# Final layer norm of the second token block split over Vector, Scalar and GpSimd, and coarser load pieces for the first HGRN weight unit

A Trainium2 kernel in raw Bass, reviewed for correctness before it was run.

## The reference

~~~python
import math
import jax
import jax.numpy as jnp
from jax import lax
import numpy as np
D_MODEL = 2048
BATCH = 1
SEQ = 256
DEPTH = 1
ALPHA = (2.0 * DEPTH) ** 0.25
BETA = (8.0 * DEPTH) ** -0.25
LN_EPS = 1e-5
RMS_EPS = 1e-6
HG_DK = 128
HG_DV = 128
HG_HEADS = D_MODEL // 128
HG_WIDTH = HG_HEADS * HG_DK
HG_CHUNK = 64
AT_DH = 128
AT_HEADS = D_MODEL // 128
AT_WIDTH = AT_HEADS * AT_DH
KV_RANK = D_MODEL // 8
IDX_HEADS = 16
IDX_DIM = 128
TOPK_MAX = 256
Q_BLOCK = 128
REL_BUCKETS = 32
REL_MAX_DIST = 128
MEM_LEN = 256
MEM_HEADS = 4
MEM_DH = D_MODEL // MEM_HEADS
PEER_HEADS = 8
PEER_NKEYS = 128
PEER_N = PEER_NKEYS * PEER_NKEYS
PEER_DKEY = 256
PEER_TOPK = 16
PEER_BLOCK = 128
IN_SIZES = (HG_WIDTH, HG_WIDTH, HG_WIDTH, HG_WIDTH, AT_WIDTH, KV_RANK, IDX_HEADS * IDX_DIM, IDX_DIM, IDX_HEADS, D_MODEL, D_MODEL)
IN_COLS = sum(IN_SIZES)
kernel_name = 'hgrn2_dsa_peer_gated_hybrid'
def layer_norm(x, g, b):
    xf = x.astype(jnp.float32)
    mu = jnp.mean(xf, axis=-1, keepdims=True)
    var = jnp.mean(jnp.square(xf - mu), axis=-1, keepdims=True)
    return ((xf - mu) * lax.rsqrt(var + LN_EPS) * g + b).astype(x.dtype)
def rms_norm(x, g):
    xf = x.astype(jnp.float32)
    return (xf * lax.rsqrt(jnp.mean(xf * xf, axis=-1, keepdims=True) + RMS_EPS) * g).astype(x.dtype)
def split_columns(t, sizes):
    idx, acc = [], 0
    for s in sizes[:-1]:
        acc += s
        idx.append(acc)
    return jnp.split(t, idx, axis=-1)
def t5_bucket(dist):
    max_exact = REL_BUCKETS // 2
    d = jnp.maximum(dist, 0)
    large = max_exact + (jnp.log(jnp.maximum(d, 1).astype(jnp.float32) / max_exact)
                         / math.log(REL_MAX_DIST / max_exact) * (REL_BUCKETS - max_exact)).astype(jnp.int32)
    large = jnp.minimum(large, REL_BUCKETS - 1)
    return jnp.where(d < max_exact, d, large)
def hgrn2_branch(q, f_raw, i, g_out, lb, norm_g):
    B, S, _ = q.shape
    C = HG_CHUNK
    N = S // C
    f = lb + (1.0 - lb) * jax.nn.sigmoid(f_raw.astype(jnp.float32))
    log_f = jnp.log(f)
    k = 1.0 - f
    def heads(t, d):
        return t.astype(jnp.float32).reshape(B, N, C, HG_HEADS, d).transpose(0, 3, 1, 2, 4)
    qh, kh, vh, gl = heads(q, HG_DK), heads(k, HG_DK), heads(i, HG_DV), heads(log_f, HG_DK)
    G = jnp.cumsum(gl, axis=3)
    G_last = G[:, :, :, -1:, :]
    G_ref = G[:, :, :, C // 2 - 1:C // 2, :]
    a = jnp.einsum('bhnik,bhnjk->bhnij', qh * jnp.exp(G - G_ref), kh * jnp.exp(G_ref - G))
    a = jnp.where(jnp.tril(jnp.ones((C, C), dtype=bool)), a, 0.0)
    o_intra = jnp.einsum('bhnij,bhnjv->bhniv', a, vh)
    q_dec = qh * jnp.exp(G)
    k_dec = kh * jnp.exp(G_last - G)
    chunk_decay = jnp.exp(G_last[:, :, :, 0, :])
    def step(state, xs):
        qd, kd, vc, dec = xs
        o = jnp.einsum('bhik,bhkv->bhiv', qd, state)
        state = dec[..., None] * state + jnp.einsum('bhjk,bhjv->bhkv', kd, vc)
        return state, o
    s0 = jnp.zeros((B, HG_HEADS, HG_DK, HG_DV), jnp.float32)
    mv = lambda t: jnp.moveaxis(t, 2, 0)
    _, o_inter = lax.scan(step, s0, (mv(q_dec), mv(k_dec), mv(vh), mv(chunk_decay)))
    o = o_intra + jnp.moveaxis(o_inter, 0, 2)
    o = o.transpose(0, 2, 3, 1, 4).reshape(B, S, HG_HEADS, HG_DV)
    o = rms_norm(o, norm_g.reshape(HG_HEADS, HG_DV).astype(jnp.float32))
    o = o.reshape(B, S, HG_WIDTH) * jax.nn.silu(g_out.astype(jnp.float32))
    return o.astype(q.dtype)
def dsa_branch(q, ckv, iq, ik, iw, kv_norm_g, ik_norm_g, ik_norm_b, w_uk, w_uv, rel_bias):
    B, S, _ = q.shape
    K = min(TOPK_MAX, S // 4)
    nb = S // Q_BLOCK
    ckv = rms_norm(ckv, kv_norm_g)
    ik = layer_norm(ik, ik_norm_g, ik_norm_b)
    q = q.reshape(B, S, AT_HEADS, AT_DH)
    q_lat = jnp.einsum('bshd,hrd->bshr', q, w_uk) * AT_DH ** -0.5
    iq = iq.reshape(B, S, IDX_HEADS, IDX_DIM)
    iw = iw * IDX_HEADS ** -0.5
    key_pos = jnp.arange(S, dtype=jnp.int32)
    def blocks(t):
        return jnp.moveaxis(t.reshape(B, nb, Q_BLOCK, *t.shape[2:]), 1, 0)
    def one_block(args):
        q_lat_b, iq_b, iw_b, start = args
        t_pos = start + jnp.arange(Q_BLOCK, dtype=jnp.int32)
        s_idx = jnp.einsum('bqhd,bsd->bqhs', iq_b, ik) * IDX_DIM ** -0.5
        score = jnp.einsum('bqhs,bqh->bqs', jax.nn.relu(s_idx), iw_b).astype(jnp.float32)
        score = jnp.where(key_pos[None, :] <= t_pos[:, None], score, -jnp.inf)
        _, sel = lax.top_k(score, K)
        valid = sel <= t_pos[None, :, None]
        c_sel = jax.vmap(lambda c, idx: c[idx])(ckv, sel)
        logits = jnp.einsum('bqhr,bqkr->bqhk', q_lat_b, c_sel).astype(jnp.float32)
        bias = rel_bias[t5_bucket(t_pos[None, :, None] - sel)]
        logits = logits + jnp.moveaxis(bias, -1, 2).astype(jnp.float32)
        logits = jnp.where(valid[:, :, None, :], logits, -jnp.inf)
        p = jax.nn.softmax(logits, axis=-1).astype(c_sel.dtype)
        o_lat = jnp.einsum('bqhk,bqkr->bqhr', p, c_sel)
        return jnp.einsum('bqhr,hrd->bqhd', o_lat, w_uv)
    starts = jnp.arange(nb, dtype=jnp.int32) * Q_BLOCK
    o = lax.map(one_block, (blocks(q_lat), blocks(iq), blocks(iw), starts))
    return jnp.moveaxis(o, 0, 1).reshape(B, S, AT_WIDTH)
def memory_cross_attention(x, mem, w_q, w_k, w_v, w_o):
    B, S, D = x.shape
    M = mem.shape[1]
    q = (x @ w_q).reshape(B, S, MEM_HEADS, MEM_DH)
    k = (mem @ w_k).reshape(B, M, MEM_HEADS, MEM_DH)
    v = (mem @ w_v).reshape(B, M, MEM_HEADS, MEM_DH)
    logits = jnp.einsum('bshd,bmhd->bhsm', q, k).astype(jnp.float32) * MEM_DH ** -0.5
    p = jax.nn.softmax(logits, axis=-1).astype(v.dtype)
    o = jnp.einsum('bhsm,bmhd->bshd', p, v).reshape(B, S, D)
    return o @ w_o
def peer_ffn(x, w_query, sub_keys, expert_u, expert_v):
    B, S, D = x.shape
    T = B * S
    xt = x.reshape(T, D)
    q = (xt @ w_query).reshape(T, PEER_HEADS, 2, PEER_DKEY // 2)
    s = jnp.einsum('thpd,hpnd->thpn', q, sub_keys).astype(jnp.float32)
    v_half, i_half = lax.top_k(s, PEER_TOPK)
    cand = v_half[:, :, 0, :, None] + v_half[:, :, 1, None, :]
    cand_idx = i_half[:, :, 0, :, None] * PEER_NKEYS + i_half[:, :, 1, None, :]
    top_s, top_pos = lax.top_k(cand.reshape(T, PEER_HEADS, -1), PEER_TOPK)
    experts = jnp.take_along_axis(cand_idx.reshape(T, PEER_HEADS, -1), top_pos, axis=-1)
    gate = jax.nn.softmax(top_s, axis=-1).astype(x.dtype)
    E = PEER_HEADS * PEER_TOPK
    nb = T // PEER_BLOCK
    def one_block(args):
        xb, eb, gb = args
        h = jax.nn.gelu(jnp.einsum('td,ted->te', xb, expert_u[eb]), approximate=False)
        return jnp.einsum('te,ted->td', gb * h, expert_v[eb])
    y = lax.map(one_block, (xt.reshape(nb, PEER_BLOCK, D), experts.reshape(nb, PEER_BLOCK, E),
                            gate.reshape(nb, PEER_BLOCK, E)))
    return y.reshape(B, S, D)
def setup_inputs(seed: int = 0) -> dict:
    key = jax.random.key(seed)
    ks = jax.random.split(key, 32)
    L, D = DEPTH, D_MODEL
    nrm = lambda k, shape, s: jax.random.normal(k, shape, jnp.float32) * s
    return {
        'x': nrm(ks[0], (BATCH, SEQ, D), 1.0),
        'mem': nrm(ks[1], (BATCH, MEM_LEN, D), 1.0),
        'w_in': nrm(ks[2], (L, D, IN_COLS), D ** -0.5),
        'lb_logits': nrm(ks[3], (L + 1, HG_WIDTH), 0.1),
        'hg_norm_g': 1.0 + nrm(ks[4], (L, HG_WIDTH), 0.02),
        'kv_norm_g': 1.0 + nrm(ks[5], (L, KV_RANK), 0.02),
        'ik_norm_g': 1.0 + nrm(ks[6], (L, IDX_DIM), 0.02),
        'ik_norm_b': nrm(ks[7], (L, IDX_DIM), 0.02),
        'w_uk': nrm(ks[8], (L, AT_HEADS, KV_RANK, AT_DH), KV_RANK ** -0.5),
        'w_uv': nrm(ks[9], (L, AT_HEADS, KV_RANK, AT_DH), KV_RANK ** -0.5 * BETA),
        'rel_bias': nrm(ks[10], (REL_BUCKETS, AT_HEADS), 0.5),
        'w_branch_a': nrm(ks[11], (L, HG_WIDTH, D), HG_WIDTH ** -0.5 * BETA),
        'w_branch_b': nrm(ks[12], (L, AT_WIDTH, D), AT_WIDTH ** -0.5 * BETA),
        'w_mix_out': nrm(ks[13], (L, D, D), D ** -0.5 * BETA),
        'ln1_g': 1.0 + nrm(ks[14], (L, D), 0.02),
        'ln1_b': nrm(ks[15], (L, D), 0.02),
        'w_cq': nrm(ks[16], (L, D, D), D ** -0.5),
        'w_ck': nrm(ks[17], (L, D, D), D ** -0.5),
        'w_cv': nrm(ks[18], (L, D, D), D ** -0.5 * BETA),
        'w_co': nrm(ks[19], (L, D, D), D ** -0.5 * BETA),
        'ln2_g': 1.0 + nrm(ks[20], (L, D), 0.02),
        'ln2_b': nrm(ks[21], (L, D), 0.02),
        'w_pq': nrm(ks[22], (L, D, PEER_HEADS * PEER_DKEY), D ** -0.5),
        'peer_keys': nrm(ks[23], (L, PEER_HEADS, 2, PEER_NKEYS, PEER_DKEY // 2), (PEER_DKEY // 2) ** -0.5),
        'peer_u': nrm(ks[24], (L, PEER_N, D), D ** -0.5),
        'peer_v': nrm(ks[25], (L, PEER_N, D), BETA),
        'ln3_g': 1.0 + nrm(ks[26], (L, D), 0.02),
        'ln3_b': nrm(ks[27], (L, D), 0.02),
    }
def reference(x, mem, w_in, lb_logits, hg_norm_g, kv_norm_g, ik_norm_g, ik_norm_b, w_uk, w_uv,
              rel_bias, w_branch_a, w_branch_b, w_mix_out, ln1_g, ln1_b, w_cq, w_ck, w_cv, w_co,
              ln2_g, ln2_b, w_pq, peer_keys, peer_u, peer_v, ln3_g, ln3_b):
    lower_bounds = jnp.cumsum(jax.nn.softmax(lb_logits.astype(jnp.float32), axis=0), axis=0)
    h = x
    for l in range(DEPTH):
        proj = h @ w_in[l]
        hq, hf, hi, hg, aq, ackv, aiq, aik, aiw, gate_a, gate_b = split_columns(proj, IN_SIZES)
        ya = hgrn2_branch(hq, hf, hi, hg, lower_bounds[l], hg_norm_g[l]) @ w_branch_a[l]
        yb = dsa_branch(aq, ackv, aiq, aik, aiw, kv_norm_g[l], ik_norm_g[l], ik_norm_b[l],
                        w_uk[l], w_uv[l], rel_bias) @ w_branch_b[l]
        mix = (jax.nn.sigmoid(gate_a) * ya + jax.nn.sigmoid(gate_b) * yb) @ w_mix_out[l]
        h = layer_norm(ALPHA * h + mix, ln1_g[l], ln1_b[l])
        ca = memory_cross_attention(h, mem, w_cq[l], w_ck[l], w_cv[l], w_co[l])
        h = layer_norm(ALPHA * h + ca, ln2_g[l], ln2_b[l])
        ff = peer_ffn(h, w_pq[l], peer_keys[l], peer_u[l], peer_v[l])
        h = layer_norm(ALPHA * h + ff, ln3_g[l], ln3_b[l])
    return h
_drawn_inputs = setup_inputs
def setup_inputs(seed=0):
    import zlib
    import numpy as np
    out = dict(_drawn_inputs(seed))
    spreads = {}
    factors = {'hg_norm_g': 5.447,
     'kv_norm_g': 8.0,
     'ik_norm_g': 5.139,
     'ik_norm_b': 6.561,
     'ln3_g': 2.897,
     'ln3_b': 2.826}
    for name, (base, spread) in spreads.items():
        noise = np.random.default_rng([zlib.crc32(name.encode()), seed]).standard_normal(out[name].shape)
        drawn = base * np.exp(spread * noise) if base else spread * noise
        out[name] = jnp.asarray(drawn.astype(out[name].dtype))
    for name, factor in factors.items():
        out[name] = (out[name] * factor).astype(out[name].dtype)
    return out
~~~

## The kernel before

This version passed the check below.

Parts that the change does not touch are left out, as marked.

~~~python
import math
from contextlib import ExitStack
import numpy as np
import concourse.bass as bass
from concourse import mybir
F32 = mybir.dt.float32
U32 = mybir.dt.uint32
ALU = mybir.AluOpType
ACT = mybir.ActivationFunctionType
AX = mybir.AxisListType
P = 128
D = 2048
SEQ = 256
TB = SEQ // P
KT = D // P
UN = 256
UPM = D // UN
DEPTH = 1
ALPHA = (2.0 * DEPTH) ** 0.25
LN_EPS = 1e-5
RMS_EPS = 1e-6
HEADS = 16
PAIRS = HEADS // 2
CHUNK = 64
NCH = SEQ // CHUNK
AT_DH = 128
IDX_DIM = 128
TOPK = min(256, SEQ // 4)
REL_BUCKETS = 32
REL_MAX_DIST = 128
MEM_HEADS = 4
MEM_DH = D // MEM_HEADS
PEER_HEADS = 8
NKEYS = 128
PK = 16
NE = PEER_HEADS * PK
BATCH = 4
BATCHES = NE // BATCH
PIECES = (0, 2, 4, 8, 12, 16)
QUARTERS = (0, 4, 8, 12, 16)
HALFWAY = (0, 8, 16)
QUADS = HEADS // 4
RING = 3
SLOTS = 6
HALF = 56
FIRST = 72
SOON = 78
GATED = 118
BEGUN = 12
HALVED = TB * NE - 4
VECTOR_AT = ((0, 64), (32, 96))
SCORES = SLOTS + 2 * RING
HG_TURNS = ((2, 2, 2, 2), (2, 2, 2, 2), (3, 3, 2, 3), (3, 3, 3, 4))
OPEN, SHUT = 46, 18
MASKED = -1e30
TAKEN = -3e38
C_HQ, C_HF, C_HI, C_HG, C_AQ = 0, D, 2 * D, 3 * D, 4 * D
C_CKV = 5 * D
C_IQ = C_CKV + 256
C_IK = C_IQ + D
IK_COLS = IDX_DIM + HEADS
C_GA = C_IK + IK_COLS
C_GB = C_GA + D
U_CKV, U_IK = 0, 1
U_HG = 2
U_CK = U_HG + 4 * PAIRS
U_IQ = U_CK + UPM
U_GA = U_IQ + UPM
U_AQ = U_GA + 2 * UPM
U_WB = U_AQ + 2 * UPM
U_MIX = U_WB + UPM
U_CV = U_MIX + UPM
U_CQ = U_CV + UPM
U_CO = U_CQ + UPM
U_PQ = U_CO + UPM
UNITS = U_PQ + UPM
SPARSE = (("AQ", 0), ("AQ", 1), ("GB", 0), ("AQ", 2), ("GB", 1), ("AQ", 3), ("GB", 2), ("GB", 3))
def sparse_unit(name, j):
    return U_AQ + 4 * j + 2 * (name == "GB")
CHUNKS = {U_GA + 8 * g + at: (g, c) for g in range(2) for c, at in enumerate((0, 1, 4, 5))}
CHUNK_KEYS = list(CHUNKS)
# ... lines 82 to 93 left out
PLACE = {key: n for n, key in enumerate(load_order())}
LOADS = len(PLACE)
ASIDE = {(0, U_PQ + 2): 0, (0, U_PQ + 3): 1}
APART = (0, U_PQ + 7)
RINGED = [key for key in load_order() if key not in ASIDE and key != APART]
RING_AT = {key: n for n, key in enumerate(RINGED)}
PIECEWISE = RINGED[:4]
def stored_at(u):
    for first, kinds, end in ((U_HG, 4, U_CK), (U_GA, 2, U_AQ), (U_AQ, 2, U_WB)):
        if first <= u < end:
            j, rest = divmod(u - first, 2 * kinds)
            return first + kinds * (2 * j + rest % 2) + rest // 2
# ... lines 106 to 132 left out
KV_AT = [[sparse_unit("AQ", 2), sparse_unit("AQ", 3), sparse_unit("GB", 2) + 1],
         [sparse_unit(name, j) + 1 for name, j in SPARSE[2:]]]
STEP = {s: n for n, s in enumerate(steps_in_order())}
# ... lines 136 to 145 left out
def arrivals():
# ... lines 147 to 153 left out
    order += [("V", SOON + n) for n in range(4)]
    done = SOON + 4
    for e in range(NE):
        order.append(("U", NE + e))
        upto = min(SOON + 4 + 4 * (e + 1) // 3, TB * NE)
        order += [("V", s) for s in range(done, upto)]
        done = upto
    order += [("V", s) for s in range(done, TB * NE)]
    return order, late
ARRIVALS, LATE = arrivals()
RING_FREE = (LATE - 2, LATE, LATE + 4)
# ... lines 165 to 178 left out
ROWS = row_buffers()
LAST_SCORES = [row for row in ARRIVALS if ROWS[row][0] == SCORES][-1]
def group(tb):
    return 4 // (tb + 1)
K_ID, K_MEAN, K_AMASK, K_RESET, K_CAUS, K_IOTA = 0, 128, 256, 384, 896, 1280
K_ALPHA = 1296
K_END = 1424
# ... lines 186 to 210 left out
def trunk_layer(nc, x_tok, x_cols, mem_cols, units, const, hits, rel_bias, lb_logits, hg_norm, ln2_cols, kv_g, ik_g, ik_b,
                w_ukv, keys_cols, ln_rows, peer_u, peer_v, rb_scratch, out):
    kc_scratch = nc.dram_tensor("kc_scratch", (P, 4096), F32, kind="Internal").ap()
    vc_scratch = nc.dram_tensor("vc_scratch", (P, 4096), F32, kind="Internal").ap()
    with ExitStack() as ctx:
        def sem(name):
            return ctx.enter_context(nc.semaphore(name))
        SIZE = 53200
        arena = ctx.enter_context(nc.sbuf_tensor("arena", [P, SIZE], F32))
# ... lines 220 to 227 left out
        W = [inside(w_ring, 4096 * s, 4096) for s in range(RING)]
        rows_area = take(SLOTS * D)
        W_aside = [inside(rows_area, 4096 * s, 4096) for s in range(2)]
        C = take(K_END)
        R_X, R_O, R_M, R_B, H0, H1, acc = (take(D) for _ in range(7))
        S = take(8192)
# ... lines 234 to 264 left out
        rows = [inside(rows_area, n * D, D) for n in range(SLOTS)] + [inside(w_ring, n * D, D) for n in range(2 * RING)] + [scores]
        fin_g, fin_b, fin_x = R_M, R_X, R_O
        sums = [acc, inside(S, 4096, D)]
        row_vectors = [[inside(S, 6656 + 512 * n, 512) for n in range(2)]] * 2 + [[inside(R_B, 512 * n, 512) for n in range(2)]]
# ... lines 269 to 286 left out
        ln_b = [inside(S, 2560 + D, D), R_B]
        spread_rows = [ln_g[1], ln_b[1], ln_g[1], ln_b[1], fin_g, fin_b]
        mem_sums = [inside(r, 1024 * n, 1024) for r in (acc, scores) for n in range(2)]
        w_sums = {"CK": [inside(rows_area, 8192 + 1024 * n, 1024) for n in range(3)],
# ... lines 291 to 304 left out
        ss, rs0, mv0, g20 = (inside(small, 96 + 2 * n, w) for n, w in enumerate((1, 1, 2, 1)))
        mv, mv3 = inside(small, 104, 2), inside(small, 106, 2)
        m8 = inside(small, 108, 8)
        nmax, esum, rec = (inside(small, 116 + 4 * n, 4) for n in range(3))
        eps_ln, eps_rms = inside(small, 128, 1), inside(small, 129, 1)
        rs, rs3 = inside(small, 130, 1), inside(small, 131, 1)
        cmax, cneg, csum, crec = (inside(small, 132 + n, 1) for n in range(4))
        ln2_g, ln2_b = inside(small, 136, KT), inside(small, 152, KT)
        warm = inside(small, 168, 1)
        g8 = inside(small, 176, 8)
        PS = ctx.enter_context(nc.psum_tensor("PS", [P, 8, 512], F32))
        PJ = [PS[:, b, :] for b in range(4)]
        B = [PS[:, 4 + b, :] for b in range(4)]
# ... lines 318 to 322 left out
        def bank_free(s):
            for name in ("CK", "CV"):
                end = STEP[0, name, UPM - 1] + 1
                if end <= s < end + 4:
                    return end if s > end else end - 1
            return s - 3
        def seven_banks(name, j):
# ... lines 330 to 370 left out
        def in_head(tb, g):
            return g * group(tb), (g + 1) * group(tb)
        w_landed = [sem(f"w_landed{s}") for s in range(RING)]
        apart_landed = sem("apart_landed")
        aside_landed = [sem(f"aside_landed{s}") for s in range(2)]
        proj_done = sem("proj_done")
        evac_done = sem("evac_done")
        act_chain, dve_chain = sem("act_chain"), sem("dve_chain")
        const_in, mem_in, row_in, rb_in, rb_out = (
            sem(n) for n in ("const_in", "mem_in", "row_in", "rb_in", "rb_out"))
        norm_rows_in = [sem(f"norm_rows_in{n}") for n in range(TB)]
        ln_in = [sem(f"ln_in{n}") for n in range(TB)]
        x_in = {k: sem(f"x_in{k}") for k in PIECES[:-1]}
        w0_in = {k: sem(f"w0_in{k}") for k in PIECES[:-2]}
        w1_in = {k: sem(f"w1_in{k}") for k in HALFWAY[:-2]}
        w2_in = {k: sem(f"w2_in{k}") for k in QUARTERS[:-2]}
        w3_in = {k: sem(f"w3_in{k}") for k in HALFWAY[:-2]}
        x1_in = sem("x1_in")
        th_in = [sem(f"th_in{n}") for n in range(2)]
        ukv_in = [sem(f"ukv_in{n}") for n in range(2)]
        xtok_in = sem("xtok_in")
        xrow_ps, xrow_sb = sem("xrow_ps"), sem("xrow_sb")
        keys_in, fin_in, out_done, ln2c_in = (sem(n) for n in ("keys_in", "fin_in", "out_done", "ln2c_in"))
        kept_out = sem("kept_out")
        kv_head_in = [sem(f"kv_head_in{n}") for n in range(2)]
        f_ready, lf_ready, g_ready, ex_ready, qk_ready = (sem(n) for n in ("f_ready", "lf_ready", "g_ready", "ex_ready", "qk_ready"))
        kd_ps, kd_sb, at_ps, at_sb, u_ps, st_sb, ot_ps, sq_sb, ms_ps, rs_sb, t2_done, gate_rd, oh_done = (
            sem(n) for n in ("kd_ps", "kd_sb", "at_ps", "at_sb", "u_ps", "st_sb", "ot_ps", "sq_sb", "ms_ps", "rs_sb",
                             "t2_done", "gate_rd", "oh_done"))
        ss_done, mv_done, rn_done, cn_done, cn_ps, cn_sb, eps_set, rb_ps, rb_sb = (
            sem(n) for n in ("ss_done", "mv_done", "rn_done", "cn_done", "cn_ps", "cn_sb", "eps_set", "rb_ps", "rb_sb"))
# ... lines 402 to 409 left out
        unit_var, ts_ps, ts_sb, tv_sb = (sem(n) for n in ("unit_var", "ts_ps", "ts_sb", "tv_sb"))
        h_final = sem("h_final")
        cl_ps, cl_rd, ce_done, cp_done, ct_ps, ct_sb, co_ps, co_sb = (
            sem(n) for n in ("cl_ps", "cl_rd", "ce_done", "cp_done", "ct_ps", "ct_sb", "co_ps", "co_sb"))
        chosen, tops_rd, gexp_done, weighed = (sem(n) for n in ("chosen", "tops_rd", "gexp_done", "weighed"))
        row_landed = [sem(f"row_landed{n}") for n in range(SCORES + 1)]
        dot_done, gelu_done, v_summed, v_used = (sem(n) for n in ("dot_done", "gelu_done", "v_summed", "v_used"))
        gated = sem("gated")
        mem_summed, w_summed, product_done, part_out, combined = (
            sem(n) for n in ("mem_summed", "w_summed", "product_done", "part_out", "combined"))
        vec_in, lnrow_ps, lnrow_sb = (sem(n) for n in ("vec_in", "lnrow_ps", "lnrow_sb"))
        w_sevened, seventh_used, gate_summed = (sem(n) for n in ("w_sevened", "seventh_used", "gate_summed"))
        gh_done, diag_done = sem("gh_done"), sem("diag_done")
        var3_done, root3_done, fin_done = sem("var3_done"), sem("root3_done"), sem("fin_done")
        end_ps = sem("end_ps")
        block = ctx.enter_context(nc.Block())
        @block.sync
        def _(sp):
            def load_unit(tb, u):
                n = RING_AT[tb, u]
                if n >= RING:
                    sp.wait_ge(proj_done, PLACE[RINGED[n - RING]] + 1)
                if tb == 0 and u in CHUNKS:
                    g, c = CHUNKS[u]
                    four = units[U_GA + 8 * g:U_GA + 8 * (g + 1)].rearrange("(u two) p c -> two p u c", two=2)[0]
                    sp.dma_start(W[n % RING].rearrange("p (u c) -> p u c", u=4),
                                 four[:, :, c * 1024:(c + 1) * 1024]).then_inc(w_landed[n % RING], 16)
                else:
                    sp.dma_start(W[n % RING], units[stored_at(u)]).then_inc(w_landed[n % RING], 16)
            def load_apart(tb, u):
                sp.wait_ge(proj_done, computed(0, U_CV + UPM - 1))
# ... lines 441 to 474 left out
                    sp.wait_ge(co_ps, MEM_HEADS + m - 1)
                there = kv_head[m % 2]
                sp.dma_start(there[:, 0:1024], kc_scratch[:, m * 1024:(m + 1) * 1024]).then_inc(kv_head_in[m % 2], 16)
                sp.dma_start(there[:, 1024:2048], vc_scratch[:, m * 1024:(m + 1) * 1024]).then_inc(kv_head_in[m % 2], 16)
            x_block = x_cols.rearrange("p (k t) -> p k t", k=KT)
            def load_piece(u, first, end, landed, width=UN):
                slot = RING_AT[0, u] % RING
                src, dst = (r.rearrange("p (k c) -> p k c", k=KT)[:, first:end, 0:width] for r in (units[stored_at(u)], W[slot]))
                sp.dma_start(dst, src).then_inc(w_landed[slot] if end == KT else landed[first], 16)
            for first, end in zip(PIECES, PIECES[1:]):
                sp.dma_start(xt.rearrange("p (k t) -> p k t", k=KT)[:, first:end, :],
                             x_block[:, first:end, 0:P]).then_inc(x_in[first], 16)
                load_piece(U_CKV, first, end, w0_in)
            for first, end in zip(HALFWAY, HALFWAY[1:]):
                load_piece(U_IK, first, end, w1_in, IK_COLS)
            for first, end in zip(QUARTERS, QUARTERS[1:]):
                load_piece(U_HG, first, end, w2_in)
            sp.wait_ge(proj_done, computed(0, U_CKV))
            for first, end in zip(HALFWAY, HALFWAY[1:]):
                load_piece(U_HG + 1, first, end, w3_in)
            for tb, u in load_order():
                if (tb, u) not in PIECEWISE and (tb, u) not in ASIDE and (tb, u) != APART:
                    load_unit(tb, u)
                if tb == 0 and u == U_CQ + 6:
                    load_aside(0, U_PQ + 2)
                if tb == 0 and u == U_CO:
                    load_apart(*APART)
                if tb == 0 and u == U_CO + 4:
                    load_aside(0, U_PQ + 3)
                if tb == 0 and u == U_HG + 2:
                    sp.dma_start(C, const).then_inc(const_in, 16)
                if u == U_GA + 6:
# ... lines 507 to 533 left out
                    sp.wait_ge(kept_out, 48)
                    for m in range(2):
                        load_kept(m)
                if tb == 1 and u == U_CQ + 4:
                    sp.wait_ge(lnrow_ps, 2)
                    load_vectors(1)
                if tb == 1 and u in (U_CQ + 6, U_CO):
                    load_kept(2 if u < U_CO else 3)
                if u == (U_PQ + 2 if tb else U_PQ):
                    sp.wait_ge(proj_done, computed(tb, U_CO + UPM - 1))
                    sp.dma_start(keys_t, keys_cols).then_inc(keys_in, 16)
            sp.wait_ge(h_final, 2)
            load_vectors(2)
            for tb in range(TB):
                done = acc if tb == 0 else fin_x
                for c in range(4):
                    sp.wait_ge(fin_done, 4 * tb + c + 1)
                    sp.dma_start(out[tb][:, c * 512:(c + 1) * 512], done[:, c * 512:(c + 1) * 512]).then_inc(out_done, 16)
            sp.wait_ge(out_done, 16 * 4 * TB)
        @block.gpsimd
        def _(pool):
            pool.wait_ge(w1_in[HALFWAY[-3]], 16)
            nc.gpsimd.memset(eps_ln, LN_EPS).then_inc(eps_set, 1)
            nc.gpsimd.memset(eps_rms, RMS_EPS).then_inc(eps_set, 1)
            pool.dma_start(lbr, lb_logits).then_inc(row_in, 16)
            pool.dma_start(hgn, hg_norm).then_inc(row_in, 16)
            pool.dma_start(inside(small, 136, 2 * KT), ln2_cols).then_inc(ln2c_in, 16)
            pool.dma_start(row_kv, kv_g.partition_broadcast(P)).then_inc(norm_rows_in[0], 16)
            pool.dma_start(row_ikg, ik_g.partition_broadcast(P)).then_inc(norm_rows_in[0], 16)
            pool.dma_start(row_ikb, ik_b.partition_broadcast(P)).then_inc(norm_rows_in[0], 16)
            pool.dma_start(table[0:32, 0:384], hits).then_inc(rb_in, 16)
            pool.dma_start(table[0:32, 384:400], rel_bias).then_inc(rb_in, 16)
# ... lines 566 to 589 left out
            def gather(kind, s):
# ... lines 591 to 598 left out
                        pool.wait_ge(proj_done, max(PLACE[key] for key in RINGED if RING_AT[key] % RING == (b - SLOTS) // 2) + 1)
                    elif b < 4:
                        pool.wait_ge(proj_done, max(PLACE[key] for key in ASIDE if ASIDE[key] == b // 2) + 1)
                elif before[0] == "U":
                    pool.wait_ge(dot_done, before[1] + 1)
                elif on_vector(before[1]):
                    pool.wait_ge(v_summed, summed_to(before[1]))
                else:
                    pool.wait_ge(v_used, used_to(before[1]))
                nc.gpsimd.indirect_dma_start(
                    out=rows[b], out_offset=None, in_=peer_u if kind == "U" else peer_v,
                    in_offset=bass.IndirectOffsetOnAxis(ap=experts[tb][:, e:e + 1], axis=0),
                ).then_inc(row_landed[b], 16)
            for kind, s in ARRIVALS:
                gather(kind, s)
        @block.tensor
        def _(pe):
            mm = nc.tensor.matmul
            def unit(tb, u, step, at, rows, act_t, width=P, halves=(0, 1), ks=range(KT), inputs=None, cols=UN):
                s = STEP[step]
                w, bank = weights(tb, u), bank_of(*step)
                parts = 2 if not rows or width > P else 1
                for n in [n for n in halves if n < parts]:
                    if n == 0 and ks[0] == 0:
                        if (tb, u) not in PIECEWISE:
                            pe.wait_ge(*weights_in(tb, u))
                        if at == 0 and s >= 4:
                            pe.wait_ge(evac_done, bank_free(s))
                    for k in ks if n == halves[0] else range(KT):
                        if inputs and n == 0:
                            inputs(k)
# ... lines 630 to 637 left out
                        ins = mm(bank[:, first:first + rhs.shape[1]], lhs, rhs, start=k == 0, stop=k == KT - 1)
                    if n == parts - 1 and k == KT - 1:
                        ins.then_inc(proj_done, 1)
            def unit_begun(tb, u, step, at, ks, act_t, inputs=None):
# ... lines 642 to 651 left out
            def unit_ended(tb, u, step, at, act_t, begun=BEGUN):
# ... lines 653 to 656 left out
                ins.then_inc(proj_done, 1)
            def first_unit(u, at, landed, bounds):
                w, bank = weights(0, u), bank_of(0, "F", 0)
                for k in range(KT):
# ... lines 661 to 735 left out
            def index_pieces(k):
                if k in HALFWAY:
                    pe.wait_ge(w1_in[k] if k in w1_in else w_landed[1], 16)
            def second_block(k):
# ... lines 740 to 789 left out
            def keys_values(tb, g):
# ... lines 791 to 801 left out
                for hh in range(n):
                    w = wukv[hh // 2] if tb == 0 else wukv[g % 2]
                    for rc in range(2):
                        mm(B[0][:, hh * width:(hh + 1) * width], w[:, rc * 256 + hh % 2 * P:rc * 256 + (hh % 2 + 1) * P],
                           ckv_t[:, rc * 256:rc * 256 + width], start=rc == 0, stop=rc == 1)
                for part in range(2):
                    w = wukv[part] if tb == 0 else wukv[g % 2]
                    keys = 0 if tb == 0 else part * P
                    for rc in range(2):
                        ins = mm(B[1][:, part * 256:(part + 1) * 256], ckv_t[:, rc * 256 + keys:rc * 256 + keys + P],
                                 w[:, 512 + rc * 256:512 + (rc + 1) * 256], start=rc == 0, stop=rc == 1)
                ins.then_inc(kv_ps, 1)
# ... lines 814 to 858 left out
            def spread_row(row, banks):
                norm, n = divmod(row, 2)
                if n == 0:
                    pe.wait_ge(vec_in, 128 * (norm + 1))
                pe.wait_ge(lnrow_sb, 4 * row)
                for c in range(4):
                    at = slice(VECTOR_AT[n][c // 2], VECTOR_AT[n][c // 2] + 1)
                    ins = mm(banks[c], mean_m[at, :], row_vectors[norm][c % 2][at, :], start=True, stop=True)
                ins.then_inc(lnrow_ps, 1)
# ... lines 868 to 925 left out
                    ins = mm(PJ[s % 4][:, h * P:(h + 1) * P], qp[k % 2][:, h * P:(h + 1) * P],
                             keys_t[:, (2 * k + h) * P:(2 * k + h + 1) * P], start=True, stop=True)
                ins.then_inc(tops_rd, 1)
            def latents(tb):
                unit(tb, U_CKV, (tb, "S0", 0), 0, True, xt, inputs=second_block if tb else first_pieces)
            def index_keys(tb):
                unit(tb, U_IK, (tb, "S0", 0), UN, True, xt, cols=IK_COLS, inputs=None if tb else index_pieces)
            def trunk(tb):
                first = tb * QUADS
                if tb == 0:
                    latents(0)
                    index_keys(0)
                for j in range(QUADS):
                    for n, name in enumerate(("F", "Q", "I", "G")):
                        if (tb, j, n) == (0, 0, 0):
                            first_unit(U_HG, 0, w2_in, QUARTERS)
                            first_unit(U_HG + 1, UN, w3_in, HALFWAY)
                        else:
                            pair(tb, U_HG + 8 * j + 2 * n, (tb, name, j), name == "I", xt)
                        if j:
                            hg_steps[n](first + j - 1)
                        elif name == "I":
                            if tb == 0:
                                pe.wait_ge(rb_in, 32)
                                mm(B[3][0:16, 0:384], table[0:32, 384:400], table[0:32, 0:384], start=True, stop=True).then_inc(rb_ps, 1)
                                pe.wait_ge(const_in, 16)
                            pe.wait_ge(cn_done, 2 * tb + 2)
                            for rc in range(2):
                                transpose(B[0][:, rc * P:(rc + 1) * P], cn[:, rc * P:(rc + 1) * P])
                            transpose(B[0][:, 256:256 + P], ikw[:, 0:P]).then_inc(cn_ps, 1)
                    if j == 0:
# ... lines 957 to 1023 left out
                if tb:
                    pe.wait_ge(lnrow_sb, 8)
                if tb == 0:
                    for j in range(UPM):
# ... lines 1028 to 1064 left out
                if tb:
                    pe.wait_ge(lnrow_sb, 16)
                if tb == 0:
                    latents(1)
                for q in range(4):
                    turn_scaled(tb, q)
                def scaled(k):
                    if k % 4 == 0:
                        q = k // 4
# ... lines 1074 to 1088 left out
            for s in range(SOON, TB * NE):
                tb, e = divmod(s, NE)
                Y = PJ if tb else B
                if s == NE - 16:
                    spread_row(5, PJ)
                if s == NE:
                    pe.wait_ge(lnrow_sb, 24)
                if not on_vector(s):
                    n = used_to(s)
# ... lines 1098 to 1112 left out
        def _(act):
            chain = Chain(act, act_chain)
            fn = nc.scalar.activation
            def mark(ins, s, value):
                ins.then_inc(s, 1)
                act.wait_ge(s, value)
            def evacuate(tb, name, j, dst, src, how=ACT.Copy, scale=1.0):
                mark(fn(dst, src, how, scale=scale), evac_done, evacuated(tb, name, j))
            def gelu(n):
# ... lines 1122 to 1218 left out
            def index_queries(tb, j):
# ... lines 1220 to 1222 left out
                evacuate(tb, "IQ", j, iq[:, j * 512:(j + 1) * 512], bank_of(tb, "IQ", j))
            def part_copy(name, j, part):
                n = nth_seven(name, j)
                bank_q, bank_r, _ = seven_banks(name, j)
                if n and part == 0:
                    act.wait_ge(combined, 3 * n)
                act.wait_ge(product_done, 6 * n + part + 1)
                dst, src = ((part_1, bank_q), (part_5, bank_r), (part_q, bank_q))[part]
                fn(dst, src[:, 0:P], ACT.Copy).then_inc(part_out, 1)
            def seven_out(name, j, copied=0):
                n, u = nth_seven(name, j), {"CK": U_CK, "CV": U_CV}[name] + j
# ... lines 1234 to 1319 left out
            def row_out(row, banks):
                act.wait_ge(lnrow_ps, row + 1)
                for c in range(4):
                    fn(spread_rows[row][:, c * 512:(c + 1) * 512], banks[c], ACT.Copy, scale=float(P)).then_inc(lnrow_sb, 1)
            def rstd(tb):
                if tb == 0:
# ... lines 1326 to 1374 left out
            def trunk(tb):
# ... lines 1376 to 1417 left out
                for j in range(4) if tb else ():
# ... lines 1419 to 1433 left out
                    if tb:
                        act.wait_ge(xrow_ps, j + 1)
                        mark(fn(H1[:, j * 512:(j + 1) * 512], B[j % 2], ACT.Copy), xrow_sb, j + 1)
                sparse_out(tb, 0)
                if tb == 0:
# ... lines 1439 to 1495 left out
            def weigh_row(s):
                tb, e = divmod(s, NE)
                gh = gates[tb][:, e:e + 1]
                if tb:
                    hg = dots[1][:, e:e + 1]
                    act.wait_ge(dot_done, s + 1)
                    chain.link(fn(hg, hg, ACT.Gelu))
                    mark(fn(gh, gh, ACT.Copy, scale=hg), gh_done, e + 1)
                if not on_vector(s):
                    n = used_to(s)
                    if n > 4:
                        act.wait_ge(v_used, n - 4)
                    mark(fn(diag[:, n % 4 * P:(n % 4 + 1) * P], ident, ACT.Copy, scale=gh), diag_done, n)
            act.wait_ge(gated, 2)
            act.wait_ge(h_final, 2)
            row_out(4, PJ)
            for s in range(SOON, NE):
                if s == NE - 12:
                    row_out(5, PJ)
                if s == GATED:
                    gate_exps(1)
                weigh_row(s)
            act.wait_ge(weighed, 2)
            for s in range(NE, TB * NE):
                if s == NE + PK:
                    act.wait_ge(var3_done, 1)
                    mark(fn(rs3, mv3[:, 1:2], ACT.Sqrt, bias=eps_ln), root3_done, 1)
                weigh_row(s)
            load_root()
            act.wait_ge(var3_done, 2)
            mark(fn(rs3, mv3[:, 1:2], ACT.Sqrt, bias=eps_ln), root3_done, 2)
        @block.vector
        def _(dve):
            chain = Chain(dve, dve_chain)
            v = nc.vector
            link = chain.link
            def mark(ins, s, value):
                ins.then_inc(s, 1)
                dve.wait_ge(s, value)
            def dot(s):
                tb, e = divmod(s, NE)
                b, nth, _ = ROWS["U", s]
                dve.wait_ge(row_landed[b], 16 * (nth + 1))
                mark(v.tensor_tensor_reduce(rows[b], rows[b], h_tok[tb], 1.0, 0.0, ALU.mult, ALU.add, dots[tb][:, e:e + 1]),
                     dot_done, s + 1)
            def add_row(s):
                tb, e = divmod(s, NE)
# ... lines 1543 to 1548 left out
            def gate(n):
                cols = slice(HALF, NE) if n else slice(0, HALF)
                dve.wait_ge(gelu_done, n + 1)
                mark(v.tensor_tensor(gates[0][:, cols], gates[0][:, cols], dots[0][:, cols], ALU.mult), gated, n + 1)
            at = [0]
            def turn(n):
                end = min(at[0] + n, LATE)
                for kind, s in ARRIVALS[at[0]:end]:
                    if kind == "U":
                        dot(s)
                    else:
# ... lines 1560 to 1562 left out
                        add_row(s)
                at[0] = end
            def top16(vals, idx, src, rest):
                link(v.max(vals[:, 0:8], src))
# ... lines 1567 to 1570 left out
            def choose(tb, k):
# ... lines 1572 to 1588 left out
                link(v.reduce_sum(idxh, eq.rearrange("p (r a) -> p r a", a=PK), AX.X))
                cols = slice(k * PK, (k + 1) * PK)
                link(v.tensor_tensor(gates[tb][:, cols], top_s, top_s[:, 0:1].to_broadcast([P, PK]), ALU.subtract))
                mark(v.scalar_tensor_tensor(experts[tb][:, cols], idxh[:, 0:PK], float(NKEYS), idxh[:, PK:2 * PK],
                                            ALU.mult, ALU.add), chosen, PEER_HEADS * tb + k + 1)
            def weigh(tb):
                dve.wait_ge(gexp_done, tb + 1)
                cols = gates[tb].rearrange("p (h r) -> p h r", r=PK)
                link(v.reduce_sum(g8, cols, AX.X))
                link(v.reciprocal(g8, g8))
                mark(v.tensor_tensor(cols, cols, g8.unsqueeze(2).to_broadcast([P, PEER_HEADS, PK]), ALU.mult), weighed, tb + 1)
            dve.wait_ge(row_in, 32)
            link(v.tensor_tensor(lbm, lbr[:, 0:16], lbr[:, 16:32], ALU.max))
            link(v.tensor_tensor(lbr[:, 0:16], lbr[:, 0:16], lbm, ALU.subtract))
            mark(v.tensor_tensor(lbr[:, 16:32], lbr[:, 16:32], lbm, ALU.subtract), lbd_done, 1)
            dve.wait_ge(lbe_done, 1)
            link(v.tensor_tensor(lbm, lbr[:, 0:16], lbr[:, 16:32], ALU.add))
            link(v.reciprocal(lbm, lbm))
            link(v.tensor_tensor(lb, lbr[:, 0:16], lbm, ALU.mult))
            link(v.tensor_scalar(omlb, lb, -1.0, 1.0, ALU.mult, ALU.add))
            def norms(tb):
# ... lines 1610 to 1620 left out
                cols = ikw[:, 0:P]
                link(v.tensor_scalar(cols, cols, mv0[:, 0:1], g20, ALU.subtract, ALU.mult))
                link(v.tensor_tensor(cols, cols, row_ikg, ALU.mult))
                mark(v.tensor_tensor(cols, cols, row_ikb, ALU.add), cn_done, 2 * tb + 2)
# ... lines 1625 to 1629 left out
            def next_states(q):
# ... lines 1631 to 1634 left out
                for g in range(4):
                    h = 4 * j + g
                    kept = states[:, h * P:(h + 1) * P]
                    new, old, update, c = ((kept, a_st[:, g * P:(g + 1) * P], B[3], 1) if tb == 0 else
                                           (a_st[:, g * P:(g + 1) * P], kept, B[2], 0))
                    end = 1024 + g * P + (c + 1) * CHUNK - 1
                    ins = v.scalar_tensor_tensor(new, old, a_ex[:, end:end + 1], update[:, g * P:(g + 1) * P], ALU.mult, ALU.add)
                    if g == 3:
                        mark(ins, st_sb, q)
# ... lines 1644 to 1761 left out
            def sum_gates(g):
                low, high = slice(0, 64), slice(64, 128)
                dve.wait_ge(proj_done, computed(0, CHUNK_KEYS[4 * g + 3]))
                link(v.tensor_copy(gate_part, regions[1]))
                def placed(t, n, part, m):
                    for j, at in ((0, high), (1, low)):
                        ins = v.tensor_tensor(ga[j][(low, high)[t], n * UN:(n + 1) * UN], regions[m][at, :], part[at, :], ALU.add)
# ... lines 1769 to 1830 left out
            def rows_scaled(tb, loads):
                rows = h_tok[tb]
                if tb:
                    dve.wait_ge(lnrow_sb, loads // 4)
                else:
                    dve.wait_ge(ln_in[0], loads)
# ... lines 1837 to 1873 left out
            def trunk(tb):
# ... lines 1875 to 1943 left out
                for j in range(4):
                    dve.wait_ge(evac_done, evacuated(tb, "WB", j))
                    cols = slice(j * 512, (j + 1) * 512)
                    link(v.tensor_tensor(yb[j % 2], gate_b[:, cols], yb[j % 2], ALU.mult))
                    mark(v.tensor_tensor(mix[:, cols], mix[:, cols], yb[j % 2], ALU.add), mixb_done, 4 * tb + j + 1)
# ... lines 1949 to 1995 left out
            def add_half(s):
                e = s - NE
                b, nth, _ = ROWS["V", s]
                half = slice(1024, 2048)
                dve.wait_ge(gh_done, e + 1)
                dve.wait_ge(row_landed[b], 16 * (nth + 1))
                link(v.scalar_tensor_tensor(sums[1][:, half], rows[b][:, half], gates[1][:, e:e + 1], sums[1][:, half],
                                            ALU.mult, ALU.add))
                if s == HALVED + 1:
                    dve.wait_ge(v_used, used_to(HALVED - 1))
                    for c in (2, 3):
                        cols = slice(c * 512, (c + 1) * 512)
                        link(v.tensor_tensor(sums[1][:, cols], sums[1][:, cols], PJ[c], ALU.add))
            def last_norm(tb, banks, done):
                parts = [sums[tb][:, c * 512:(c + 1) * 512] for c in range(4)]
                if tb:
                    parts[0:2] = banks[0:2]
                    for c in (2, 3, 0, 1):
                        if c < 2:
                            dve.wait_ge(end_ps, c + 1)
                        link(v.bn_stats(stats[:, 48 + 6 * c:54 + 6 * c], parts[c]))
                else:
                    for c in range(4):
                        link(v.tensor_tensor(parts[c], parts[c], banks[c], ALU.add))
                        link(v.bn_stats(stats[:, 48 + 6 * c:54 + 6 * c], parts[c]))
                mark(v.bn_aggr(mv3, stats[:, 48:72]), var3_done, tb + 1)
                dve.wait_ge(lnrow_sb, 24)
                for c in range(4):
                    cols = slice(c * 512, (c + 1) * 512)
                    link(v.scalar_tensor_tensor(done[:, cols], parts[c], mv3[:, 0:1], fin_g[:, cols], ALU.subtract, ALU.mult))
                dve.wait_ge(root3_done, tb + 1)
                link(v.reciprocal(rs3, rs3))
                for c in range(4):
                    cols = slice(c * 512, (c + 1) * 512)
                    mark(v.scalar_tensor_tensor(done[:, cols], done[:, cols], rs3, fin_b[:, cols], ALU.mult, ALU.add),
                         fin_done, 4 * tb + c + 1)
            for kind, s in ARRIVALS[LATE:]:
                if kind == "U":
                    dot(s)
                    k, more = divmod(s - NE, 4)
                    if more == 1 and k + 1 < PEER_HEADS:
                        choose(1, k + 1)
                else:
                    if s == GATED + 8:
                        weigh(1)
                    if s == NE + PK:
                        dve.wait_ge(v_used, used_to(NE - 1))
                        last_norm(0, B, acc)
                    if on_vector(s):
                        add_row(s)
                    if s >= HALVED:
                        add_half(s)
            last_norm(1, PJ, fin_x)
def columns(a):
    return a.reshape(a.shape[0], KT, P).transpose(2, 1, 0).reshape(P, KT * a.shape[0])
# ... lines 2051 to 2053 left out
def kernel(**inputs):
# ... lines 2055 to 2098 left out
    args = [nc.dram_tensor(n, v.shape, mybir.dt.from_np(v.dtype), kind="ExternalInput").ap() for n, v in arrays.items()]
    rb_scratch = nc.dram_tensor("rb_scratch", (HEADS, P, 384), F32, kind="Internal").ap()
    out = nc.dram_tensor("out", (TB, P, D), F32, kind="ExternalOutput").ap()
# ... lines 2102 to 2105 left out
~~~

## The change

The tail of the kernel is the last layer norm of token block 1, which ran on the Vector engine except for the root, which Scalar computed. The change lets Vector centre column quarters 2 and 3 first. Scalar then multiplies them by the reciprocal root, GpSimd adds the bias row, and Vector finishes quarters 0 and 1 in parallel. Three new semaphores, `centred`, `scaled` and `fin_aside`, carry the hand-offs, and the output stores follow the new order. Separately, the first HGRN weight unit is loaded in two pieces instead of four, which gives back two semaphores.

~~~diff
--- before.py
+++ after.py
@@ -36,9 +36,8 @@
 NE = PEER_HEADS * PK
 BATCH = 4
 BATCHES = NE // BATCH
 PIECES = (0, 2, 4, 8, 12, 16)
-QUARTERS = (0, 4, 8, 12, 16)
 HALFWAY = (0, 8, 16)
 QUADS = HEADS // 4
 RING = 3
 SLOTS = 6
@@ -382,9 +381,9 @@
         ln_in = [sem(f"ln_in{n}") for n in range(TB)]
         x_in = {k: sem(f"x_in{k}") for k in PIECES[:-1]}
         w0_in = {k: sem(f"w0_in{k}") for k in PIECES[:-2]}
         w1_in = {k: sem(f"w1_in{k}") for k in HALFWAY[:-2]}
-        w2_in = {k: sem(f"w2_in{k}") for k in QUARTERS[:-2]}
+        w2_in = {k: sem(f"w2_in{k}") for k in HALFWAY[:-2]}
         w3_in = {k: sem(f"w3_in{k}") for k in HALFWAY[:-2]}
         x1_in = sem("x1_in")
         th_in = [sem(f"th_in{n}") for n in range(2)]
         ukv_in = [sem(f"ukv_in{n}") for n in range(2)]
@@ -421,8 +420,9 @@
         w_sevened, seventh_used, gate_summed = (sem(n) for n in ("w_sevened", "seventh_used", "gate_summed"))
         gh_done, diag_done = sem("gh_done"), sem("diag_done")
         var3_done, root3_done, fin_done = sem("var3_done"), sem("root3_done"), sem("fin_done")
         end_ps = sem("end_ps")
+        centred, scaled, fin_aside = sem("centred"), sem("scaled"), sem("fin_aside")
         block = ctx.enter_context(nc.Block())
         @block.sync
         def _(sp):
             def load_unit(tb, u):
@@ -486,9 +486,9 @@
                              x_block[:, first:end, 0:P]).then_inc(x_in[first], 16)
                 load_piece(U_CKV, first, end, w0_in)
             for first, end in zip(HALFWAY, HALFWAY[1:]):
                 load_piece(U_IK, first, end, w1_in, IK_COLS)
-            for first, end in zip(QUARTERS, QUARTERS[1:]):
+            for first, end in zip(HALFWAY, HALFWAY[1:]):
                 load_piece(U_HG, first, end, w2_in)
             sp.wait_ge(proj_done, computed(0, U_CKV))
             for first, end in zip(HALFWAY, HALFWAY[1:]):
                 load_piece(U_HG + 1, first, end, w3_in)
@@ -545,10 +545,13 @@
             sp.wait_ge(h_final, 2)
             load_vectors(2)
             for tb in range(TB):
                 done = acc if tb == 0 else fin_x
-                for c in range(4):
-                    sp.wait_ge(fin_done, 4 * tb + c + 1)
+                for c in (2, 3, 0, 1) if tb else range(4):
+                    if tb and c > 1:
+                        sp.wait_ge(fin_aside, c - 1)
+                    else:
+                        sp.wait_ge(fin_done, 4 * tb + c + 1)
                     sp.dma_start(out[tb][:, c * 512:(c + 1) * 512], done[:, c * 512:(c + 1) * 512]).then_inc(out_done, 16)
             sp.wait_ge(out_done, 16 * 4 * TB)
         @block.gpsimd
         def _(pool):
@@ -610,8 +613,13 @@
                     in_offset=bass.IndirectOffsetOnAxis(ap=experts[tb][:, e:e + 1], axis=0),
                 ).then_inc(row_landed[b], 16)
             for kind, s in ARRIVALS:
                 gather(kind, s)
+            pool.wait_ge(lnrow_sb, 24)
+            for c in (2, 3):
+                part = slice(c * 512, (c + 1) * 512)
+                pool.wait_ge(scaled, c - 1)
+                nc.gpsimd.tensor_tensor(fin_x[:, part], fin_x[:, part], fin_b[:, part], ALU.add).then_inc(fin_aside, 1)
         @block.tensor
         def _(pe):
             mm = nc.tensor.matmul
             def unit(tb, u, step, at, rows, act_t, width=P, halves=(0, 1), ks=range(KT), inputs=None, cols=UN):
@@ -937,9 +945,9 @@
                     index_keys(0)
                 for j in range(QUADS):
                     for n, name in enumerate(("F", "Q", "I", "G")):
                         if (tb, j, n) == (0, 0, 0):
-                            first_unit(U_HG, 0, w2_in, QUARTERS)
+                            first_unit(U_HG, 0, w2_in, HALFWAY)
                             first_unit(U_HG + 1, UN, w3_in, HALFWAY)
                         else:
                             pair(tb, U_HG + 8 * j + 2 * n, (tb, name, j), name == "I", xt)
                         if j:
@@ -1523,8 +1531,12 @@
                 weigh_row(s)
             load_root()
             act.wait_ge(var3_done, 2)
             mark(fn(rs3, mv3[:, 1:2], ACT.Sqrt, bias=eps_ln), root3_done, 2)
+            for c in (2, 3):
+                part = fin_x[:, c * 512:(c + 1) * 512]
+                act.wait_ge(centred, c)
+                mark(fn(part, part, ACT.Copy, scale=rs3), scaled, c - 1)
         @block.vector
         def _(dve):
             chain = Chain(dve, dve_chain)
             v = nc.vector
@@ -2019,15 +2031,28 @@
                         link(v.tensor_tensor(parts[c], parts[c], banks[c], ALU.add))
                         link(v.bn_stats(stats[:, 48 + 6 * c:54 + 6 * c], parts[c]))
                 mark(v.bn_aggr(mv3, stats[:, 48:72]), var3_done, tb + 1)
                 dve.wait_ge(lnrow_sb, 24)
-                for c in range(4):
+                if tb:
+                    for c in (2, 3):
+                        cols = slice(c * 512, (c + 1) * 512)
+                        mark(v.scalar_tensor_tensor(done[:, cols], parts[c], mv3[:, 0:1], fin_g[:, cols], ALU.subtract,
+                                                    ALU.mult), centred, c)
+                        if c == 2:
+                            dve.wait_ge(root3_done, 2)
+                            mark(v.reciprocal(rs3, rs3), centred, 2)
+                else:
+                    for c in range(4):
+                        cols = slice(c * 512, (c + 1) * 512)
+                        link(v.scalar_tensor_tensor(done[:, cols], parts[c], mv3[:, 0:1], fin_g[:, cols], ALU.subtract,
+                                                    ALU.mult))
+                    dve.wait_ge(root3_done, 1)
+                    link(v.reciprocal(rs3, rs3))
+                for c in range(2 if tb else 4):
                     cols = slice(c * 512, (c + 1) * 512)
-                    link(v.scalar_tensor_tensor(done[:, cols], parts[c], mv3[:, 0:1], fin_g[:, cols], ALU.subtract, ALU.mult))
-                dve.wait_ge(root3_done, tb + 1)
-                link(v.reciprocal(rs3, rs3))
-                for c in range(4):
-                    cols = slice(c * 512, (c + 1) * 512)
+                    if tb:
+                        link(v.scalar_tensor_tensor(done[:, cols], parts[c], mv3[:, 0:1], fin_g[:, cols], ALU.subtract,
+                                                    ALU.mult))
                     mark(v.scalar_tensor_tensor(done[:, cols], done[:, cols], rs3, fin_b[:, cols], ALU.mult, ALU.add),
                          fin_done, 4 * tb + c + 1)
             for kind, s in ARRIVALS[LATE:]:
                 if kind == "U":
~~~

## The check

The check is the build for the chip, then a run in the instruction-level simulator with its race detector on. The run must end, and the outputs must be finite and agree with the reference within bounds. The ways it can end:

A. it passes
B. a data race: two accesses to the same memory (SBUF, PSUM or DRAM) that nothing orders, a PSUM bank conflict among them
C. a semaphore race: a wait that different increments can meet, or an increment or clear that is not ordered with a wait and can change what the wait sees
D. deadlock or hang: instructions wait on each other for ever, whether the build finds the cycle, the simulator stops, or the run times out
E. NaN or inf turns up in an output or on the way
F. wrong values: finite, but they differ from the reference by more than the check allows
G. a read of memory that was never written or still holds another tile's data, or an access out of bounds
H. the build refuses the kernel: no space, an operand or instruction that the hardware rules do not allow, or a check of the builder such as low-precision accumulation
I. the chip stops the program with an error

## The review, before the run

**Highest risk: the count of `centred` in `last_norm(1, PJ, fin_x)`.**
- The Vector engine's `mark(ins, s, value)` does `ins.then_inc(s, 1)` and then `dve.wait_ge(s, value)`. The value must therefore equal the number of increments issued so far.
- `centred` is new and starts at 0. Only Vector increments it, and only when `tb` is 1.
- Trip `c = 2`: `mark(v.scalar_tensor_tensor(...), centred, c)` raises it from 0 to 1, then Vector waits for `centred >= 2`.
- The second increment is on `mark(v.reciprocal(rs3, rs3), centred, 2)`, which comes later in the same Vector stream. The third is the `c = 3` trip.
- Vector is thus waiting for an increment it would issue itself after the wait. No other engine touches the semaphore with an increment; ACT only does `act.wait_ge(centred, c)`.
- The intended totals look like 1, 2, 3: quarter 2, reciprocal, quarter 3. The values waited for are 2, 2, 3. The first should be 1.

**What the other engines do then.**
- ACT gets `var3_done` 2, writes the root, raises `root3_done` to 2, and stops at `centred >= 2`.
- GpSimd passes `lnrow_sb` 24 and stops at `scaled >= 1`.
- SP finishes the four stores of block 0, then stops at `fin_aside >= 1`.
- Nothing can release any of them, so the run cannot end.

**The rest of the hand-off, supposing that wait were right.**
- ACT reads `rs3` and quarter 2 after `centred` 2, which covers both the centring and the reciprocal. Quarter 3 is covered by 3. Safe.
- `scaled` counts 1 and 2 through `c - 1`. ACT's own `mark` matches, and GpSimd waits with the same values. Safe.
- `fin_aside` counts 1 and 2, and SP waits `c - 1` for `c` in (2, 3). Safe.
- `fin_done` reaches 4 in block 0, then 5 and 6 in block 1. SP waits for 5 and 6. Safe.
- `out_done` still receives 8 stores of 16, which equals `16 * 4 * TB`. Safe.
- `fin_b` is written by ACT in `row_out(5, PJ)`. GpSimd's `pool.wait_ge(lnrow_sb, 24)` needs all six rows of four copies. Safe.
- Vector's quarters 0 and 1 and the aside quarters 2 and 3 are disjoint columns of `fin_x`. `rs3` is only read after the reciprocal. Safe.
- `parts[0:2]` are PSUM banks read after `end_ps` 1 and 2. GpSimd touches only `fin_x` and `fin_b` in SBUF, so the ban on GpSimd reaching PSUM is kept.
- The Scalar copy with a per-partition `scale` is a form already used in `weigh_row`. Numerics change only in rounding.

**Load pieces.**
- `w2_in` now has key 0 only. `load_piece(U_HG, 0, 8, w2_in)` raises it, and the piece ending at `KT` raises `w_landed`.
- `first_unit(U_HG, 0, w2_in, HALFWAY)` takes the same form as the `w3_in` call beside it, which passed before.
- A leftover use of `QUARTERS` in an omitted part would fail at build, but none is visible.

**Build resources and names.**
- Semaphores go down by two and up by three, a net of one. The visible ones are well below 256, though a reserved range is not shown.
- `scaled` is also a local function in the Tensor engine's `trunk`. That is a nested scope and does not rebind the semaphore.

**Least trusted place:** the first `mark(..., centred, c)` in `last_norm`. Everything before it is ordered as in the version that passed, so the stall should be the first failure.

Chances: A 2, B 1, C 1, D 93, E 0, F 1, G 0, H 2, I 0.

Forecast: D

## The result

The version deadlocked.

~~~text
DeadlockException: Deadlock detected!
simulate(): machine quiescent with 8 timeline(s) still parked — deadlock:
  core 0 I-14065: parked on SemWait { wait: SyncWait { sync_type: semaphore, id: 252, ant_name: Some("centred"), wait_mode: sem_ge_imm, wait_value: Some(2), wait_reg: None }, receive_overhead_ns: 8 }
  core 0 I-14067: parked on DeviceAcquire { device: Engine { engine: Activation, component: WAIT_STAGE }, role: OTHER, parts: DeviceParts { mask: 65535, mode: 0 } }
  core 0 I-17919: parked on SemWait { wait: SyncWait { sync_type: semaphore, id: 252, ant_name: Some("centred"), wait_mode: sem_ge_imm, wait_value: Some(2), wait_reg: None }, receive_overhead_ns: 11 }
  core 0 I-17933: parked on DeviceAcquire { device: Engine { engine: Pool, component: WAIT_STAGE }, role: OTHER, parts: DeviceParts { mask: 65535, mode: 0 } }
  core 0 I-17940: parked on SemWait { wait: SyncWait { sync_type: semaphore, id: 97, ant_name: Some("barrier_Pool_Activation_PE_DVE_SP_release"), wait_mode: sem_ge_imm, wait_value: Some(1), wait_reg: None }, receive_overhead_ns: 12 }
  core 0 I-2781: parked on SemWait { wait: SyncWait { sync_type: semaphore, id: 253, ant_name: Some("scaled"), wait_mode: sem_ge_imm, wait_value: Some(1), wait_reg: None }, receive_overhead_ns: 35 }
  core 0 I-2783: parked on DeviceAcquire { device: Engine { engine: Pool, component: WAIT_STAGE }, role: OTHER, parts: DeviceParts { mask: 65535, mode: 0 } }
  core 0 I-663: parked on SemWait { wait: SyncWait { sync_type: semaphore, id: 254, ant_name: Some("fin_aside"), wait_mode: sem_ge_imm, wait_value: Some(1), wait_reg: None }, receive_overhead_ns: 0 }
  Core 0: DVE waits for an instruction of its own.
  Core 0: DVE is stuck at I-17919 (EventSemaphore, just before kernel.py:2042): centred (Sem252) is 1 and must be >= 2. DVE I-17920 (Reciprocal, kernel.py:2042) would add 1, but comes 1 instruction after this wait, on the same engine; 1 more instruction would add to it.
  Core 0: PE is stuck at I-17940 (EventSemaphore, just after kernel.py:1114): barrier_Pool_Activation_PE_DVE_SP_release (Sem97) is 0 and must be >= 1. PL I-17947 (EventSemaphore) would add 4, but comes 5 instructions after I-2781, where PL is stuck.
  Core 0: SP is stuck at I-663 (DMACopy, kernel.py:554): fin_aside (Sem254) is 0 and must be >= 1. PL I-2781 (TensorTensor, kernel.py:621) would add 1, but PL is stuck at it; 1 more instruction would add to it.
[cut]
~~~

## The repair

A later version passed the same check. Against the failing version:

~~~diff
--- before.py
+++ after.py
@@ -2030,19 +2030,19 @@
                     for c in range(4):
                         link(v.tensor_tensor(parts[c], parts[c], banks[c], ALU.add))
                         link(v.bn_stats(stats[:, 48 + 6 * c:54 + 6 * c], parts[c]))
                 mark(v.bn_aggr(mv3, stats[:, 48:72]), var3_done, tb + 1)
                 dve.wait_ge(lnrow_sb, 24)
                 if tb:
                     for c in (2, 3):
                         cols = slice(c * 512, (c + 1) * 512)
                         mark(v.scalar_tensor_tensor(done[:, cols], parts[c], mv3[:, 0:1], fin_g[:, cols], ALU.subtract,
-                                                    ALU.mult), centred, c)
+                                                    ALU.mult), centred, 2 * c - 3)
                         if c == 2:
                             dve.wait_ge(root3_done, 2)
                             mark(v.reciprocal(rs3, rs3), centred, 2)
                 else:
                     for c in range(4):
                         cols = slice(c * 512, (c + 1) * 512)
                         link(v.scalar_tensor_tensor(done[:, cols], parts[c], mv3[:, 0:1], fin_g[:, cols], ALU.subtract,
                                                     ALU.mult))
                     dve.wait_ge(root3_done, 1)
~~~

## Why

**The fault.** Three lines of `last_norm(1, PJ, fin_x)` make a wait depend on an increment behind it in the same stream. The loop is `for c in (2, 3):`, and its first instruction ends in `centred, c)`. The helper is:

`ins.then_inc(s, 1)`
`dve.wait_ge(s, value)`

So each `mark` adds 1 and then holds the Vector engine until the semaphore reaches `value`. The value has to be the number of increments issued so far. `centred` starts at 0 and only Vector increments it. In code order on Vector:

1. Trip `c = 2`: the `scalar_tensor_tensor` completes and `centred` goes from 0 to 1.
2. The same `mark` waits for `centred >= 2`. This is the waiter.
3. `dve.wait_ge(root3_done, 2)` comes next.
4. `mark(v.reciprocal(rs3, rs3), centred, 2)` would raise it to 2. This is the holder, and it stands after the waiter.
5. Trip `c = 3` would raise it to 3.

The waiter at 2 waits for the holder at 4, which the same engine issues only after 2. The tool says so: "centred (Sem252) is 1 and must be >= 2", and the Reciprocal "would add 1, but comes 1 instruction after this wait, on the same engine". The "1 more instruction" it mentions matches the `c = 3` trip.

**How the others stop.** All of them stand behind that wait.
- ACT writes the root, raises `root3_done` to 2, and meets `act.wait_ge(centred, c)` with `c = 2`. A second timeline is parked on `centred` 2.
- GpSimd comes to `pool.wait_ge(scaled, c - 1)`, and the tool shows a timeline waiting for `scaled` to reach 1.
- SP comes to `sp.wait_ge(fin_aside, c - 1)` and is reported stuck there: `fin_aside` is 0 and must be at least 1.
- PE has reached the closing barrier, whose release Pool would issue after its stuck instruction.

**The repair.** One line changes: `centred, c)` becomes `centred, 2 * c - 3)`. That gives 1 for `c = 2` and 3 for `c = 3`. The waits on Vector are then 1, 2, 3 against increments 1, 2, 3, so every wait is met by increments already issued.

It is a cure. No ordering is dropped: ACT still takes quarter 2 at `centred` 2, after both the centring and the reciprocal, and quarter 3 at 3. The later version passed the same check, race detector included.

**What has no part in it.** The change from `QUARTERS` to `HALFWAY` for the first weight unit, the new store order on SP, the `fin_aside` adds on GpSimd and the `scaled` marks on ACT are absent from the repair diff.

**Not settled.** The report is cut, and it does not explain every parked timeline, such as the `DeviceAcquire` entries. These runs do not show whether the new split saves time.

## On a chip

The fault would also hang a chip: the wait needs an increment from a later instruction of the same engine stream, so it is never met. This rests on the code's order and on the Trainium skill's "Debugging Trainium Hangs", which names unsatisfiable semaphore waits as a cause of hangs and an execution that outlives its timeout, returned as `NRT_TIMEOUT` or status 1204, as what a hung kernel ends in; no chip run is shown.

## The review in hindsight

The review was right in letter and in place. The deciding step was to write the increments of `centred` in stream order (quarter 2, reciprocal, quarter 3) beside the values waited for: "The intended totals look like 1, 2, 3: quarter 2, reciprocal, quarter 3. The values waited for are 2, 2, 3. The first should be 1." The tool's report gives the same 1 against 2, and the repair sets that first value to 1. The stops it forecast for ACT, GpSimd and SP also agree with the report.

One closing was weaker than it sounded. "The visible ones are well below 256" judged the semaphore budget by what could be seen, though the review added that a reserved range is not shown. The report gives `centred`, `scaled` and `fin_aside` the ids 252, 253 and 254, close to the top of the 256 that the Trainium skill allows a core. The ids alone do not tell how many are in use, but they leave little comfort for a change that adds one. The build went through, so this did not alter the outcome.

## What to carry to other kernels

Where a helper both adds 1 to a semaphore and waits on it, and a single engine makes all its increments, list all the increments of that semaphore in stream order and compare the nth value with n. A loop variable passed as the value is suspect as soon as another increment of the same semaphore sits inside the loop body. A wait that only a later instruction of the same engine can meet never ends, and it stops every engine further down the hand-off.
